# A change to a kernel

A Trainium2 kernel in raw Bass. Each change is traced through the code before it is run; then its result is given, and at the end why.

## The inputs

From the reference program:

~~~python
D_MODEL = 1024
BATCH = 1
SEQ = 1024
DEPTH = 1
DEC_BATCH = 8
DEC_SEQ = 1
PAST_LEN = 2048
PAGE_SIZE = 128
HEAD_DIM = 64
A_HEADS = 8
KV_HEADS = 2
GROUP = A_HEADS // KV_HEADS
CMP_STRIDE = 16
CMP_LEN = 2 * CMP_STRIDE
SEL_BLOCK = 64
N_SELECT = 16
WINDOW = 512
Q_BLOCK = 128
ATTN_SCALE = HEAD_DIM ** -0.5
B_HEADS = 8
B_DK = 128
B_DV = 64
HGRN_CHUNK = 32
D_FF = 4 * D_MODEL
DEEPNORM_ALPHA = (2.0 * DEPTH) ** 0.25
DEEPNORM_BETA = (8.0 * DEPTH) ** -0.25
LN_EPS = 1e-5
NEG = -1e30
FORCE = 1e6
Q_A = A_HEADS * HEAD_DIM
KV_A = 2 * KV_HEADS * HEAD_DIM
GATE_A = 3 * A_HEADS
Q_B = B_HEADS * B_DK
F_B = B_HEADS * B_DK
I_B = B_HEADS * B_DV
G_B = B_HEADS * B_DV
MERGE = 2 * D_MODEL
SPLITS = (Q_A, KV_A, KV_A, KV_A, GATE_A, Q_B, F_B, I_B, G_B, MERGE)
D_IN = Q_A + 3 * KV_A + GATE_A + Q_B + F_B + I_B + G_B + MERGE
kernel_name = 'nsa_hgrn2_deepnorm_hybrid_step'
~~~

The reference program's inputs, by name, type and shape:

~~~text
x_prompt: float32 [1, 1024, 1024]
x_sample: float32 [8, 1, 1024]
cache_cmp_kv: float32 [1, 160, 128, 2, 2, 64]
cache_sel_kv: float32 [1, 160, 128, 2, 2, 64]
cache_win_kv: float32 [1, 8, 512, 2, 2, 64]
state_hgrn: float32 [1, 8, 8, 128, 64]
page_table: int32 [8, 16]
w_in: float32 [1, 1024, 6424]
cmp_w: float32 [1, 2, 32, 64, 64]
cmp_pos: float32 [1, 2, 32, 64]
hgrn_lb_logits: float32 [2, 1024]
hgrn_norm_g: float32 [1, 64]
w_br_a: float32 [1, 512, 1024]
w_br_b: float32 [1, 512, 1024]
w_out: float32 [1, 1024, 1024]
ln1_g: float32 [1, 1024]
ln1_b: float32 [1, 1024]
w_up: float32 [1, 1024, 4096]
w_down: float32 [1, 4096, 1024]
ln2_g: float32 [1, 1024]
ln2_b: float32 [1, 1024]
~~~

## The kernel

This version passes the check below. Parts that the changes do not touch are left out, as marked.

~~~python
from contextlib import ExitStack
import numpy as np
import concourse.bass as bass
from concourse import mybir
F32 = mybir.dt.float32
F32R = mybir.dt.float32r
BF16 = mybir.dt.bfloat16
I32 = mybir.dt.int32
U32 = mybir.dt.uint32
ALU = mybir.AluOpType
ACT = mybir.ActivationFunctionType
AX = mybir.AxisListType
P = 128
D = 1024
KD = D // P
SEQ = 1024
NQ = SEQ // P
NB = 8
T = SEQ + NB
HD = 64
# ... lines 21 to 23 left out
STRIDE = 16
NCMP_P = SEQ // STRIDE
# ... lines 26 to 43 left out
CONSTS = {}
def constants():
# ... lines 46 to 73 left out
    at, out = 0, []
# ... lines 75 to 94 left out
class Steps:
    def __init__(self, eng, sem):
        self.eng, self.sem, self.n = eng, sem, 0
    def __call__(self, ins):
        ins.then_inc(self.sem, 1)
        self.n += 1
        self.eng.wait_ge(self.sem, self.n)
def hybrid_step(nc, x_p, x_s, c_cmp, c_sel, c_win, state, table, w_in, cmp_w, cmp_pos, lb_logits, norm_g,
                w_br_a, w_br_b, w_out, ln1_g, ln1_b, w_up, w_down, ln2_g, ln2_b, consts, kpos, dbias, before_d,
                y_p, y_s_out, cmp_p, sel_p, win_p, hg_p, cmp_s, sel_s, win_s, hg_s):
    with ExitStack() as ctx:
# ... lines 106 to 111 left out
        def const(name, rows=P):
            at, n = CONSTS[name]
            return K[0:rows, at:at + n]
        ident = const("ident")
        at, n = CONSTS["cmpmask"]
        masks = sb("masks", [P, at + n], BF16)
        def mask(name, i=0, n=P):
            at = CONSTS[name][0] + i * n
            return masks[:, at:at + n]
# ... lines 121 to 123 left out
        aT = sb("aT", [P, 4, T])
# ... lines 125 to 128 left out
        arena_at = (nc.sbuf_base + 31) // 32 * 32
        arena = sb("arena", [P, ARENA])
        PS = ctx.enter_context(nc.psum_tensor("PS", [P, 8, 512], F32))
        def rounded(name, base, at, *dims):
            assert base + 4 * (at + int(np.prod(dims))) <= arena_at + 4 * ARENA
            return nc.alloc_sbuf_tensor_at(name, [P, *dims], F32R, offset=base + 4 * at)
        def view(at, *dims, rows=P):
            n = int(np.prod(dims))
            assert at + n <= ARENA, (at, n)
            v = arena[0:rows, at:at + n]
            names = "abcd"[:len(dims)]
            if len(dims) > 1:
                v = v.rearrange(f"p ({' '.join(names)}) -> p {' '.join(names)}",
                                **{names[i]: dims[i] for i in range(1, len(dims))})
            return v
# ... lines 144 to 148 left out
        small = view(o, 64); o += 64
# ... lines 150 to 152 left out
        o_kept = o = (o + 7) // 8 * 8
        hA = view(o, 10, T); o += 10 * T
        kvtok = view(o, NQ, 768); o += NQ * 768
        o_kc = o; o += 2 * NCMP_P
        vcN = view(o, 2, HD, rows=NCMP_P); o += 2 * HD
        o_k = o; o += 4 * SEQ
        hG = view(o, T, rows=24)
        cmpT = view(o, 4, NCMP_P, rows=HD)
        cmpK = view(o + 256, 4, NCMP_P, rows=HD)
        posrow = arena[64:65, o:o + SEQ + 2 * NCMP_P]
        PT = [view(o, 2, 512)]
        o += SEQ + 2 * NCMP_P
# ... lines 165 to 171 stand in the diff
        xhA = rounded("x_high_att", arena_at, o_kvtok, KD, T)
        xl = rounded("x_low", xT_at, 0, KD, T)
        whA = rounded("w_high_att", arena_at, o_kvtok + KD * T, 2, KD, P)
# ... lines 175 to 185 stand in the diff
        xt_ps, xt_act, xt_dve = sem("xt_turned"), sem("xt_copied_act"), sem("xt_copied_dve")
        w_in_s = [sem(f"w_loaded{i}") for i in range(WR)]
        u_ps, u_act = sem("unit_chunk_ready"), sem("unit_chunk_copied")
        wh_act, wl_dve = sem("weight_high_parts"), sem("weight_low_parts")
        x_dve, x_pool = sem("x_whole_again_dve"), sem("x_whole_again_pool")
# ... lines 191 to 193 left out
        cp_ps, cp_act, cp_dve = sem("cmp_parts_ready"), sem("cmp_copied_act"), sem("cmp_steps_dve")
        kc_act, kc_dve = sem("compressed_k_high"), sem("compressed_k_low")
        ka_act, ka_dve, ka_pool, pos_in = sem("k_high_staged"), sem("k_low_staged"), sem("positions_staged"), sem("positions_loaded")
        q_s, ss_ps, e_act, m_dve, p_dve, q_row = (sem("q_staged"), sem("scores_ready"), sem("exp_done"), sem("max_done"),
                                      sem("probs_scaled"), sem("slope_row_set"))
        dch = sem("dve_steps")
        t_ps, t_act, t_dve, pv_ps, o_act = (sem("probs_turned"), sem("probs_copied_act"), sem("probs_copied_dve"),
# ... lines 201 to 203 left out
        wv = w_in[0].rearrange("(k p) c -> p k c", p=P)
        wv = (wv[:, 0:4], wv[:, 4:8])
        units = [(wv, C_QA + P * i, P, hA[:, i, :], ACT.Copy) for i in range(10)]
        units += [(wv, C_GLA, 24, hG, ACT.Sigmoid)]
        NU_ATT = len(units)
# ... lines 209 to 219 stand in the diff
                return [(0, P * b, P, P * b) for b in range(i + 1)]
            lo = max(0, i - 4)
            return [(1, P * b, P, P * (b - lo)) for b in range(lo, i + 1)] + [(2, 0, NCMP_P, 640)]
        def groups(j):
            bl = blocks(j)
            return [bl[:4]] + ([bl[4:]] if len(bl) > 4 else [])
        first_group = [0]
        second_groups = [0]
        for j in range(NJ):
            first_group.append(first_group[-1] + len(groups(j)))
            second_groups.append(second_groups[-1] + len(groups(j)) - 1)
        def evacuations(gr):
# ... lines 232 to 238 stand in the diff
        raww = view(o - 4096, NB, 4, P)
        ktd = view(o, 2, 512); o += 1024
        Prow = view(o, NSEL + NWIN + NCMP_S, rows=NROW)
        rk1 = view(o, NBLK_S, NBLK_S, rows=16)
        rk2 = view(o + NBLK_S * NBLK_S, NBLK_S, NBLK_S, rows=16)
# ... lines 244 to 264 left out
        before = view(o, NBLK_S, NBLK_S, rows=16)
        acc8 = view(o_kept + 4096, 2, P)
# ... lines 267 to 392 left out
        def _(sp):
# ... lines 394 to 401 left out
            sp.dma_start(posrow, kpos).then_inc(pos_in, 16)
# ... lines 403 to 412 left out
            for c in range(2):
                for part in range(2):
                    sp.dma_start(cw2[:, c, :, HD * part:HD * (part + 1)],
                                 cmp_w[0, c, STRIDE * part:STRIDE * (part + 1)].rearrange(
                                     "(q two) d e -> (two d) q e", two=2)).then_inc(cw_in, 16)
# ... lines 418 to 513 left out
        def split_product(pe, out, wh, wlow, xh, xlow):
            tiles = len(wh)
# ... lines 516 to 519 left out
        def split_high(act, n, dst):
            m = units[n][2]
            act.wait_ge(w_in_s[n % WR], 32 * (n // WR + 1))
            act.activation(dst[:, :, 0:m], wring[:, n % WR, :, 0:m], ACT.Copy).then_inc(wh_act, 1)
# ... lines 524 to 546 left out
        def _(pe):
# ... lines 548 to 564 left out
            for t in range(NQ + 1):
# ... lines 566 to 569 left out
                for j in range(6):
                    mm = pe.transpose(PS[0:n, bank + j // 4, P * (j % 4):P * (j % 4 + 1)],
                                      hA[:, 4 + j, P * t:P * t + n], ident)
                    if j == 3:
                        mm.then_inc(kt_ps, 1)
                pe.transpose(PS[0:n, bank + 1, 256:280], hG[0:24, P * t:P * t + n], ident[0:24, 0:24]).then_inc(kt_ps, 1)
            pe.wait_ge(cw_in, 16 * 16)
            pe.wait_ge(kt_dve, 3 * (NQ + 1))
            for c in range(2):
                for g in range(2):
                    for l in range(STRIDE):
                        mm = pe.matmul(PS[:, 4 + g, c * NCMP_P:(c + 1) * NCMP_P],
                                       cw64[HD * g:HD * (g + 1), c, l, :],
                                       hA[HD * g:HD * (g + 1), 4 + c, l:SEQ:STRIDE],
# ... lines 584 to 587 left out
                                   cpos[:, c, q:q + 1], start=(q == 0), stop=(q == 15))
            mm.then_inc(cp_ps, 1)
            pe.wait_ge(cp_dve, 3)
            for g in range(2):
                mm = pe.transpose(PS[0:NCMP_P, 3, HD * g:HD * (g + 1)], cmpK[:, 2 + g, :], ident[0:HD, 0:HD])
            mm.then_inc(cp_ps, 1)
# ... lines 594 to 611 stand in the diff
                g = h // 4
                if not wc:
                    spans = [(0, g, k0, min(512, P * (i + 1) - k0), k0) for k0 in range(0, P * (i + 1), 512)]
                else:
                    lo, n = P * max(0, i - 4), P * min(i + 1, 5)
                    spans = [(1, g, lo + k0, min(512, n - k0), k0) for k0 in range(0, n, 512)]
# ... lines 618 to 634 stand in the diff
                h, i, wc = job(j)
                if gi == 0:
                    pe.wait_ge(p_dve, j + 1)
                    if j >= 1:
                        pe.wait_ge(t_act, j)
                else:
                    if second_groups[j] >= 1:
                        pe.wait_ge(t_dve, second_groups[j])
# ... lines 643 to 668 stand in the diff
            for j in range(NJ + 1):
                if j + 2 < NJ:
                    scores(j + 2)
# ... lines 672 to 680 stand in the diff
            pe.matmul(PS[:, 7, 0:NB], const("pagespread", PAGES), tabf, start=True, stop=True).then_inc(pe_r, 1)
            pe.matmul(PS[0:NROW, 6, 0:24], const("ownT", NB), gates[0:NB, NQ, :], start=True, stop=True).then_inc(pe_r, 1)
            def cmp_turn(n):
                pe.wait_ge(raw_in[n % 2], 16 * (n // 2 + 1))
                for a, (c, par, q) in enumerate((c, par, q) for c in range(2) for par in range(2) for q in range(4)):
                    if a % 4 == 0 and n >= 1:
                        pe.wait_ge((cx_act, cx_dve)[c], 4 * (n - 1) + 2 * (par + 1))
                    at = 256 * (2 * q + par) + P * c
                    mm = pe.transpose(PS[:, a // 4, P * (a % 4):P * (a % 4 + 1)], raw[:, n % 2, at:at + P], ident)
# ... lines 690 to 704 left out
            for n in range(18):
# ... lines 706 to 709 left out
                if n >= 3 and n % 2:
                    b = (n - 3) // 2
                    pe.wait_ge(kv_d, b + 1)
                    pe.transpose(PS[:, 4 + 2 * (b % 2), 256:384], vct[:, b % 2, :], ident).then_inc(vc_ps, 1)
# ... lines 714 to 719 left out
            pe.matmul(PS[0:16, 1, 0:NCMP_S], const("gsum", NROW), P_cmp, start=True, stop=True).then_inc(pe_r, 1)
            pe.wait_ge(rank_s, 1)
            pe.matmul(PS[0:NROW, 6, 0:NBLK_S], const("gspread", 16), blkm[:, 3, :], start=True, stop=True).then_inc(pe_r, 1)
# ... lines 723 to 772 left out
            for b in range(NB):
                cols, r0 = slice(8 * b, 8 * b + 8), 32 * (b % 4)
# ... lines 775 to 817 left out
            for h in range(HG):
# ... lines 819 to 850 left out
                for t in range(NQ):
                    out = PS[:, bank, DV * t:DV * (t + 1)]
                    pe.matmul(out, atm[:, t, :], vt[:, t, DV * h:DV * (h + 1)], start=True, stop=False,
                              skip_group_check=True)
# ... lines 855 to 879 left out
            for s in range(NM):
                i, ci = s // 3, s % 3
                c0, cn = CHUNKS[ci]
# ... lines 883 to 886 left out
                for ab in range(2):
# ... lines 888 to 892 left out
                    split_product(pe, PS[:, 4 * (s % 2) + ab, 0:cn], [whM[:, 2 * (i % 2) + ab, k] for k in range(KD)],
                                  [wl[:, n % WR, k] for k in range(KD)], [xhM[:, k, c0:c0 + cn] for k in range(KD)],
                                  [xl[:, k, c0:c0 + cn] for k in range(KD)]).then_inc(g_ps, 1)
# ... lines 896 to 930 left out
            def up(i):
                n = U_U + i
                pe.wait_ge(wl_dve, SPLITS_U + i + 1)
                for ci, (c0, cn) in enumerate(CHUNKS):
# ... lines 935 to 937 left out
                    split_product(pe, unit_out(x, P, cn), [whM[:, i % 2, k] for k in range(KD)],
                                  [wl[:, n % WR, k] for k in range(KD)], [x1h[:, k, c0:c0 + cn] for k in range(KD)],
                                  [xl[:, k, c0:c0 + cn] for k in range(KD)]).then_inc(u_ps, 1)
            def down(g):
# ... lines 942 to 944 left out
                for t in range(NQ + 1):
                    tk = slice(P * t, P * t + toks(t))
                    for half in range(2):
                        d, cols = 18 * g + 2 * t + half, slice(512 * half, 512 * (half + 1))
                        if d >= 3:
                            pe.wait_ge(dn_dve, d - 2)
                        split_product(pe, PS[0:toks(t), 5 + d % 3, :], [u[:, j, 1, tk] for j in range(2)],
                                      [u[:, j, 0, tk] for j in range(2)], [wdh[:, j, cols] for j in range(2)],
                                      [w[:, j, cols] for j in range(2)]).then_inc(dn_ps, 1)
# ... lines 954 to 960 left out
        def _(act):
            act.wait_ge(c_in, 16)
            act.activation(masks[:, :], K[:, 0:masks.shape[1]], ACT.Copy).then_inc(mk_act, 1)
            for t in range(NQ + 1):
# ... lines 965 to 967 left out
                for half in range(2):
                    act.wait_ge(xt_ps, 2 * t + half + 1)
                    act.activation(xhA[:, 4 * half:4 * half + 4, P * t:P * t + n],
                                   PS[:, 2 * (t % 2) + half, :].rearrange("p (j n) -> p j n", j=4)[:, :, 0:n], ACT.Copy
                                   ).then_inc(xt_act, 1)
            def unit_copy(n):
                v, c, m, dst, fn = units[n]
                for ci, (c0, cn) in enumerate(CHUNKS):
                    act.wait_ge(u_ps, 3 * n + ci + 1)
                    act.activation(dst[0:m, c0:c0 + cn], unit_out(3 * n + ci, m, cn), fn).then_inc(u_act, 1)
            for n in range(NU_ATT):
                if 1 <= n < NU_ATT - 1:
# ... lines 980 to 1025 stand in the diff
            act.activation(kc1[0:HD, :, :], cmpK[:, 0:2, :], ACT.Copy).then_inc(kc_act, 1)
            exp(0)
# ... lines 1028 to 1049 stand in the diff
                act.wait_ge(dc_ps, 2 * b + 2)
                if b >= 1:
                    act.wait_ge(kv_d, b)
                act.activation(tmp1, PS[HD:P, 4 + 2 * (b % 2):6 + 2 * (b % 2), 0:256].rearrange(
                    "p c (g n) -> p c g n", g=2), ACT.Copy).then_inc(kv_a, 1)
            for n in range(16):
                for s in range(2):
# ... lines 1057 to 1059 left out
                    for g in range(2):
                        act.activation(xt_of(n, 0, s, g), PS[HD * g:HD * (g + 1), s, :].rearrange("p (q n) -> p q n", q=4),
                                       ACT.Copy).then_inc(cx_act, 1)
# ... lines 1063 to 1068 left out
            ast(act.activation(P_cmp, P_cmp, ACT.Exp, bias=dsm[:, 0:1], accum_out=dsm[:, 3:4]))
            act.wait_ge(vc_s, NB)
            for m in range(16):
                act.wait_ge(raw_in[m % 2], 16 * ((m + 16) // 2 + 1))
                act.activation(vall[:, m // 2, 8 * (m % 2):8 * (m % 2) + 8, :],
                               raw[:, m % 2, :].rearrange("p (l c) -> p l c", l=8)[:, :, P:2 * P], ACT.Copy).then_inc(v_s, 1)
# ... lines 1075 to 1077 left out
                act.activation(ktd[:, 0, :], PS[:, 4, :], ACT.Copy).then_inc(d_act, 1)
            for b in range(NB):
                act.wait_ge(d_ps, 96 + b + 1)
                act.wait_ge(sc_ps, (31, 32)[b] if b < 2 else 33 + b - 1)
                act.activation(ktd[:, b % 2, :], PS[:, 4 + b % 2, :], ACT.Copy).then_inc(d_act, 1)
# ... lines 1083 to 1090 left out
            act.activation(lbt[:, 3, :], lbt[:, 3, :], ACT.Exp).then_inc(lb_act, 1)
            act.activation(lbt[:, 4, :], lbt[:, 4, :], ACT.Exp).then_inc(lb_act, 1)
# ... lines 1093 to 1109 left out
            def decay(h):
# ... lines 1111 to 1115 left out
                act.activation(lfb, lcb, ACT.Exp, scale=-1.0).then_inc(he, 1)
                act.wait_ge(he, 2 * h + 1)
                act.activation(lcb, lcb, ACT.Exp).then_inc(he, 1)
# ... lines 1119 to 1140 left out
            act.activation(xhM[:, 0, :], xT[:, 0, :], ACT.Copy).then_inc(xh_act, 1)
            for ab in range(2):
                split_high(act, U_M + ab, whM[:, ab])
            for k in range(1, KD):
                act.activation(xhM[:, k, :], xT[:, k, :], ACT.Copy).then_inc(xh_act, 1)
# ... lines 1146 to 1175 left out
            for i in range(F_FF // P):
# ... lines 1177 to 1179 left out
                for ci, (c0, cn) in enumerate(CHUNKS):
                    act.wait_ge(u_ps, 3 * (U_U + i - (U_U - U_M)) + ci + 1)
                    act.activation(uT[g % 2][:, i % 2, 0, c0:c0 + cn], unit_out(3 * i + ci, P, cn), ACT.Relu).then_inc(relu_act, 1)
                act.wait_ge(sq_dve, i + 1)
                act.activation(uR[g % 2][:, i % 2, 1, :], uT[g % 2][:, i % 2, 0, :], ACT.Copy).then_inc(uh_act, 1)
                if i + 2 < F_FF // P:
                    split_high(act, U_U + i + 2, whM[:, i % 2])
                if i % 2 == 1:
# ... lines 1188 to 1190 left out
                    act.activation(wdh[:, :, :], wdn[:, g % 2], ACT.Copy).then_inc(wdh_act, 1)
            rn = Steps(act, l2_r)
            for t in range(NQ + 1):
# ... lines 1194 to 1198 left out
                act.activation(x1[0:n, t, :], x1[0:n, t, :], ACT.Identity, scale=rstd2[0:n, t, 1:2],
                               bias=rstd2[0:n, t, 2:3]).then_inc(l2_n, 1)
        @block.vector
        def _(dve):
            for t in range(NQ + 1):
# ... lines 1204 to 1206 left out
                for half in range(2):
                    dve.wait_ge(xt_act, 2 * t + half + 1)
                    s = (slice(None), slice(4 * half, 4 * half + 4), slice(P * t, P * t + n))
                    dve.tensor_tensor(xl[s], PS[:, 2 * (t % 2) + half, :].rearrange("p (j n) -> p j n", j=4)[:, :, 0:n],
                                      xhA[s].bitcast(F32), ALU.subtract).then_inc(xt_dve, 1)
# ... lines 1212 to 1214 left out
            for k in range(5):
                dve.tensor_tensor(xT[:, k, :], xl[:, k, :].bitcast(F32), xhA[:, k, :].bitcast(F32), ALU.add).then_inc(x_dve, 1)
# ... lines 1217 to 1226 left out
            def low_k(g):
                for br in range(2):
                    k = hA[HD * g:HD * (g + 1), 6 + 2 * br, 0:SEQ]
                    dve.tensor_copy(k1[HD:P, br, g, :], k).then_inc(ka_dve, 1)
                    dve.wait_ge(ka_act, 2 * g + br + 1)
# ... lines 1232 to 1251 stand in the diff
            cps(dve.memset(cmpK[:, :, :], 0.0))
            for c in range(2):
                s = slice(2 * c, 2 * c + 2)
                ins = dve.scalar_tensor_tensor(
                    out=cmpK[:, s, 0:NCMP_P - 1],
                    in0=PS[0:HD, 4:6, c * NCMP_P:(c + 1) * NCMP_P - 1],
                    scalar=cb[0:HD, c:c + 1], in1=cmpT[:, s, 1:NCMP_P], op0=ALU.add, op1=ALU.add)
                if c:
                    cps(ins)
            dve.wait_ge(cp_ps, 2)
            cps(dve.tensor_copy(vcN, PS[0:NCMP_P, 3, 0:P].rearrange("p (g e) -> p g e", g=2)))
# ... lines 1263 to 1268 stand in the diff
                steps.n += 1
# ... lines 1270 to 1276 stand in the diff
                    ins = dve.tensor_reduce(nm[:, 1:2], sc[:, 640:704], AX.X, ALU.max, negate=True)
                    if i == 0:
                        steps(ins)
                        steps(dve.tensor_scalar(nm[:, 1:2], nm[:, 1:2], 1e29, None, ALU.min))
                    else:
                        mark(ins)
                dve.tensor_reduce(nm[:, 0:1], sc[:, 0:n], AX.X, ALU.max, negate=True).then_inc(m_dve, 1)
            def scale(j):
                h, i, wc = job(j)
                dve.wait_ge(e_act, exps(j))
                sm = small[:, 16 * (j % 4):16 * (j % 4) + 16]
                w = 2 if wc else 1
                if wc and i == 0:
                    steps(dve.tensor_scalar(sm[:, 5:6], sm[:, 5:6], 1e-30, None, ALU.max))
# ... lines 1291 to 1309 stand in the diff
            maxima(1)
            scale(0)
            for j in range(NJ):
                if j + 2 < NJ:
                    maxima(j + 2)
                if j + 1 < NJ:
                    scale(j + 1)
# ... lines 1317 to 1324 stand in the diff
            for g in range(2):
                for r in range(4):
                    h = 4 * g + r
                    dve.tensor_scalar(qf[HD * g:HD * (g + 1), h:h + 72 * (NB - 1) + 1:72],
                                      hA[HD * (h % 2):HD * (h % 2 + 1), h // 2, SEQ:T], HD ** -0.5, None, ALU.mult)
            dve.tensor_copy(knew[:, 0, :], hA[:, 6, SEQ:T])
            dve.tensor_copy(knew[:, 1, :], hA[:, 8, SEQ:T])
# ... lines 1332 to 1336 left out
            for half in range(2):
                dve.wait_ge(pe_r, 1)
                dve.tensor_scalar(idx[:, half, :], PS[:, 7, 0:NB], 16.0, const("half")[:, half:half + 1],
                                  ALU.mult, ALU.add).then_inc(ix_s, 1)
            dve.wait_ge(pe_r, 2)
            rs(dve.tensor_tensor(g64, PS[0:NROW, 6, 0:24],
                                 const("headsel", NROW).unsqueeze(2).to_broadcast([NROW, 8, 3]), ALU.mult))
            rs(dve.tensor_reduce(grow[:, 0:3], g64.rearrange("p (h c) -> p c h", c=3), AX.X, ALU.add))
            dve.memset(kcd[:, :, NCMP_S - 1:NCMP_S], 0.0)
            ds(dve.memset(vct[:, :, NCMP_S - 1:NCMP_S], 0.0))
            def blocks_of(b):
# ... lines 1348 to 1350 left out
                for c in range(2):
                    for g in range(2):
                        dst = kcd[:, b, :] if c == 0 else vct[:, b % 2, :]
                        ins = dve.scalar_tensor_tensor(
                            out=dst[HD * g:HD * (g + 1), 0:NCMP_S - 1],
                            in0=PS[0:HD, 4 + 2 * (b % 2) + c, NCMP_S * g:NCMP_S * (g + 1) - 1],
                            scalar=cb[0:HD, c:c + 1], in1=tmp1[:, c, g, 1:NCMP_S], op0=ALU.add, op1=ALU.add)
                ins.then_inc(kv_d, 1)
# ... lines 1359 to 1460 left out
            def turned_out(h):
                for s in (9, 10):
                    i = wstep(h, s)
                    dve.wait_ge(w_ps, i + 1)
                    c0 = 512 * (s - 9)
# ... lines 1466 to 1468 left out
            def prepare(h):
# ... lines 1470 to 1480 left out
                dve.tensor_tensor_scan(lcb, const("fresh"), lfb, 0.0, ALU.mult, ALU.add).then_inc(hs, 1)
# ... lines 1482 to 1491 left out
            for h in range(HG):
                if h >= 1 and h % 2 == 0:
                    turned_out(h - 1)
                for s in (2, 3):
                    i = wstep(h, s)
                    dve.wait_ge(w_ps, i + 1)
                    for j in range(4):
                        ins = dve.copy_predicated(atm[:, 4 * (s - 2) + j, :], maskb, PS[:, 5 + i % 3, P * j:P * (j + 1)])
                    ins.then_inc(w_dve, 1)
                for c in range(NCH):
# ... lines 1502 to 1505 left out
                    if c == 0:
                        ins = dve.tensor_copy(Sb[:, 0, :], Ub[:, 0, :])
                    else:
                        ins = dve.scalar_tensor_tensor(out=Sb[:, c, :], in0=Sb[:, c - 1, :], scalar=dec[:, c:c + 1],
                                                       in1=Ub[:, c, :], op0=ALU.mult, op1=ALU.add)
                    ins.then_inc(s_s, 1)
# ... lines 1512 to 1519 left out
                dve.tensor_reduce(hsm[:, 0:8], sqb, AX.X, ALU.add).then_inc(lb_s, 1)
# ... lines 1521 to 1554 left out
            def x_low(k):
                dve.wait_ge(xh_act, k + 1)
                dve.tensor_tensor(xl[:, k, :], xT[:, k, :], xhM[:, k, :].bitcast(F32), ALU.subtract).then_inc(xl_dve, 1)
# ... lines 1558 to 1562 left out
            for s in range(NM):
                i, ci = s // 3, s % 3
                c0, cn = CHUNKS[ci]
# ... lines 1566 to 1576 left out
            def norm(t, done):
# ... lines 1578 to 1585 left out
                dve.tensor_tensor(y, y, lng[0:n, 1, :], ALU.add).then_inc(done, 1)
            def x1_low(t):
                for half in range(2):
                    dve.wait_ge(xt1_act, 2 * t + half + 1)
                    at = (slice(None), slice(4 * half, 4 * half + 4), slice(P * t, P * t + toks(t)))
                    dve.tensor_tensor(xl[at], PS[:, 4 + 2 * (t % 2) + half, :].rearrange("p (j n) -> p j n", j=4)[:, :, 0:toks(t)],
                                      x1h[at].bitcast(F32), ALU.subtract).then_inc(x1l_dve, 1)
            dve.wait_ge(ln_in, 32)
            for t in range(NQ + 1):
# ... lines 1595 to 1597 left out
                dve.scalar_tensor_tensor(out=x1[0:n, t, :], in0=xr[0:n, t % 2, :], scalar=ALPHA,
                                         in1=PS[0:n, 2 * (t % 2):2 * (t % 2) + 2, :].rearrange("p a n -> p (a n)"),
                                         op0=ALU.mult, op1=ALU.add).then_inc(f_dve, 1)
# ... lines 1601 to 1617 left out
            def hidden_low(i):
                g = i // 2
                dve.wait_ge(uh_act, i + 1)
                dve.tensor_tensor(uR[g % 2][:, i % 2, 0, :], uT[g % 2][:, i % 2, 0, :],
                                  uR[g % 2][:, i % 2, 1, :].bitcast(F32), ALU.subtract).then_inc(ul_dve, 1)
# ... lines 1623 to 1631 left out
            def shift(t):
                dve.wait_ge(l2_g, t + 1)
                y = x1[0:toks(t), t, :]
                dve.tensor_tensor(y, y, lng[0:toks(t), 1, :], ALU.add).then_inc(y_s, 1)
            for g in range(NG + 1):
# ... lines 1637 to 1644 left out
                else:
                    for t in range(NQ + 1):
# ... lines 1647 to 1651 left out
                        for half in range(2):
# ... lines 1653 to 1657 left out
                            dve.tensor_tensor(y, y, PS[0:n, 5 + d % 3, :], ALU.add).then_inc(dn_dve, 1)
# ... lines 1659 to 1663 left out
                if g < NG:
                    dve.wait_ge(wdh_act, g + 1)
                    dve.tensor_tensor(wdl[:, g % 2], wdn[:, g % 2], wdh[:, :, :].bitcast(F32), ALU.subtract
                                      ).then_inc(wdl_dve, 1)
            shift(NQ - 1)
            shift(NQ)
        @block.gpsimd
        def _(pool):
            pool.wait_ge(u_ps, 3 * NU_ATT)
            pool.wait_ge(xt_dve, 2 * (NQ + 1))
            for k in range(5, KD):
# ... lines 1675 to 1686 stand in the diff
                b, half = (n % 16) // 2, n % 2
                if n >= 2:
                    pool.wait_ge(d_ps, 4 * (n - 1) if n <= 17 else 64 + 2 * (n - 17))
                if n >= 18:
                    pool.wait_ge(v_s, n - 17)
# ... lines 1692 to 1735 left out
~~~

## The check

Each version is built for the chip and then run in the instruction-level simulator with its race detector on. The run must end, and the outputs must be finite and agree with the reference within bounds. A version can fail by a data race, a semaphore race, a deadlock, NaN or inf, wrong values, a read of memory that it has not written, or a refusal by the build. The simulator fills memory that was never written with NaN and refuses most reads of bytes that still belong to an earlier tile. The race detector takes semaphore waits and drains, with what follows from them, as order. Queue order serves between TensorE's matmuls and transposes, except in the row-tile case below; on another engine it does not order a compute instruction's write after an earlier compute instruction's read, whatever the distance. It also counts as data races, when nothing orders them, two engines on one PSUM bank and 32-partition quadrant, reads included; two matmuls from different row tiles of one tiling mode into one bank and quadrant; and two Pool instructions in which different Q7 cores both read or both write the same 16 partitions, the cores being counted from each operand's start partition. A wait on an engine's compute instruction covers its earlier compute instructions. Most reads of SBUF or PSUM bytes last written under another tensor's name are refused, padding included.

## Change 1, to the kernel above

~~~diff
--- before.py
+++ after.py
@@ -165,7 +165,7 @@
         o_q = o; o += 2 * SEQ
         cw64 = view(o, 2, STRIDE, P)
         xs = view(o + SEQ, 3, D)
-        PT += [view(o, 2, 512)]; o += SEQ
+        PT += [view(o, 2, 512), view(o_kept + 5 * T, 2, 512)]; o += SEQ
         o_q1 = o; o += SEQ
         pr = view(o, 2, SEQ); o += 2 * SEQ
         o_kvtok = o_kept + 10 * T
@@ -175,11 +175,11 @@
         wl = rounded("w_low", wring_at, 0, WR, KD, P)
         k1 = rounded("k_high_twice", arena_at, o_k, 2, 2, SEQ)
         k2 = [[rounded(f"k_low{br}{g}", arena_at, o_kept + tile * T, SEQ) for g, tile in enumerate(tiles)]
-              for br, tiles in enumerate(((7, 4), (9, 5)))]
+              for br, tiles in enumerate(((7, 6), (9, 8)))]
         kc1 = rounded("kc_high_twice", arena_at, o_kc, 2, NCMP_P)
         kc2 = rounded("kc_low", arena_at, o, 2, NCMP_P)
         q1 = [rounded("q_high_low0", arena_at, o_q, SEQ), rounded("q_high_low1", arena_at, o_q1, SEQ)]
-        q2 = [rounded("q_high0", arena_at, o_q + SEQ, SEQ), rounded("q_high1", arena_at, o_kept + 6 * T, SEQ)]
+        q2 = [rounded("q_high0", arena_at, o_q + SEQ, SEQ), rounded("q_high1", arena_at, o_kept + 4 * T, SEQ)]
         ph = sem("phase_done")
         c_in, mk_act = sem("consts_loaded"), sem("masks_ready")
         x_in = [sem(f"x_in{i}") for i in range(3)]
@@ -209,11 +209,11 @@
         CHUNKS = [(T // 3 * i, T // 3) for i in range(3)]
         def unit_out(x, m, cn):
             return PS[0:m, x % 5, 0:cn]
-        heads = [(h, i) for h in range(8) for i in range(NQ)]
-        NJ = 2 * len(heads)
+        NJ = 16 * NQ
+        NOUT = 4 * NQ
         def job(j):
-            h, i = heads[j // 2]
-            return h, i, j % 2
+            pair, i, wc, two = j // 32, j // 4 % NQ, j // 2 % 2, j % 2
+            return 2 * pair + two, i, wc
         def blocks(j):
             h, i, wc = job(j)
             if not wc:
@@ -232,7 +232,7 @@
             full = sum(n == P for _, _, n, _ in gr)
             return [(P, 0, P * full)] * (full > 0) + [(NCMP_P, P * full, P * (full + 1))] * (full < len(gr))
         def exps(j):
-            return 3 * (j // 2) + (1 if j % 2 == 0 else 3)
+            return 6 * (j // 4) + (1, 2, 4, 6)[j % 4]
         NSEL, NWIN = PAST + 1, WINDOW + 1
         o = o_kept
         raw = view(o, 2, 8 * 256); o += 2 * 8 * 256
@@ -594,18 +594,18 @@
             def scores(j):
                 h, i, wc = job(j)
                 if j % 16 == 0:
-                    pe.wait_ge(q_s, 2 * (h + 1))
-                    pe.wait_ge(q_row, 2 * (h + 1))
+                    pe.wait_ge(q_s, 4 * (j // 16 + 1))
+                    pe.wait_ge(q_row, 4 * (j // 16 + 1))
                 if j % 64 == 0:
                     pe.wait_ge(ka_act, 2 * (h // 4 + 1))
                     pe.wait_ge(ka_dve, 4 * (h // 4 + 1))
-                    pe.wait_ge(ka_pool, 2 * (h // 4 + 1))
+                    pe.wait_ge(ka_pool, (2, 5)[h // 4])
                 if j == 0:
                     pe.wait_ge(mk_act, 1)
-                if j == 1:
+                if j == 2:
                     pe.wait_ge(kc_act, 1)
                     pe.wait_ge(kc_dve, 2)
-                    pe.wait_ge(ka_pool, 5)
+                    pe.wait_ge(ka_pool, 3)
                 if j >= 2:
                     pe.wait_ge(e_act, exps(j - 2))
                 qa, qb = q1[h % 2][:, P * i:P * (i + 1)], q2[h % 2][0:65, P * i:P * (i + 1)]
@@ -618,17 +618,17 @@
                 n = spans[-1][3] + spans[-1][4]
                 adds = [(n - P, mask("causal"))] + ([(0, mask("winlow"))] if wc and i >= 4 else [])
                 for br, g, k0, n, col in spans:
-                    out = PS[:, 2 * wc + col // 512, col % 512:col % 512 + n]
+                    out = PS[:, 2 * (j % 2) + col // 512, col % 512:col % 512 + n]
                     pe.matmul(out, qa, k1[:, br, g, k0:k0 + n], start=True, stop=False)
                     mine = [(c, m) for c, m in adds if col <= c < col + n]
                     mm = pe.matmul(out, qb, k2[br][g][0:65, k0:k0 + n], start=False, stop=True)
                     for c, m in mine:
-                        mm = pe.matmul(PS[:, 2 * wc + c // 512, c % 512:c % 512 + P], mask("ident"), m, start=False,
+                        mm = pe.matmul(PS[:, 2 * (j % 2) + c // 512, c % 512:c % 512 + P], mask("ident"), m, start=False,
                                        stop=True, skip_group_check=True)
                 if wc:
-                    pe.matmul(PS[:, 3, 128:128 + NCMP_P], qa, kc1[:, g, :], start=True, stop=False)
-                    mm = pe.matmul(PS[:, 3, 128:128 + NCMP_P], qb, kc2[0:65, g, :], start=False, stop=True)
-                    mm = pe.matmul(PS[:, 3, 128:128 + NCMP_P], mask("ident"), mask("cmpmask", i, NCMP_P), start=False, stop=True,
+                    pe.matmul(PS[:, 2 * (j % 2) + 1, 128:128 + NCMP_P], qa, kc1[:, g, :], start=True, stop=False)
+                    mm = pe.matmul(PS[:, 2 * (j % 2) + 1, 128:128 + NCMP_P], qb, kc2[0:65, g, :], start=False, stop=True)
+                    mm = pe.matmul(PS[:, 2 * (j % 2) + 1, 128:128 + NCMP_P], mask("ident"), mask("cmpmask", i, NCMP_P), start=False, stop=True,
                                    skip_group_check=True)
                 mm.then_inc(ss_ps, 1)
             def turn(j, gi):
@@ -643,26 +643,25 @@
                 for b, (br, k0, n, col) in enumerate(groups(j)[gi]):
                     mm = pe.transpose(PS[0:n, 4 + gi, P * b:P * (b + 1)], pr[:, j % 2, col:col + n], ident)
                 mm.then_inc(t_ps, 1)
-            def pv(j, gi):
-                h, i, wc = job(j)
-                g = h // 4
-                if gi == 0:
-                    pe.wait_ge(t_act, j + 1)
-                    if j % 2 == 0 and j >= 4:
-                        pe.wait_ge(o_act, j // 2 - 1)
-                else:
-                    pe.wait_ge(t_dve, second_groups[j] + 1)
-                last_g = gi == len(groups(j)) - 1
-                for b, (br, k0, n, col) in enumerate(groups(j)[gi]):
+            def pv(n):
+                h, i, wc = job(2 * n)
+                g, j1 = h // 4, 2 * n + 1
+                pe.wait_ge(t_act, j1 + 1)
+                pe.wait_ge(t_dve, second_groups[j1 + 1])
+                if wc == 0 and n >= 4:
+                    pe.wait_ge(o_act, n // 2 - 1)
+                bl = blocks(2 * n)
+                for b, (br, k0, r, col) in enumerate(bl):
                     if br == 2:
                         v = vcN[:, g, :]
                     else:
                         at = 384 + 256 * br + HD * g
                         v = kvtok[:, k0 // P, at:at + HD]
-                    first = wc == 0 and gi == 0 and b == 0
-                    last = wc == 1 and last_g and b == len(groups(j)[gi]) - 1
-                    mm = pe.matmul(PS[HD * (h % 2):HD * (h % 2 + 1), 6 + i % 2, 0:P], v[0:n, :], PT[j % 2][0:n, gi, P * b:P * (b + 1)],
-                                   start=first, stop=last)
+                    for two in range(2):
+                        mm = pe.matmul(PS[HD * two:HD * (two + 1), 6 + i % 2, 0:P], v[0:r, :],
+                                       PT[(2 * n + two) % 3][0:r, b // 4, P * (b % 4):P * (b % 4 + 1)],
+                                       start=(wc == 0 and b == 0), stop=(wc == 1 and b == len(bl) - 1),
+                                       skip_group_check=True)
                 mm.then_inc(pv_ps, 1)
             scores(0)
             scores(1)
@@ -672,9 +671,8 @@
                 if j < NJ:
                     for gi in range(len(groups(j))):
                         turn(j, gi)
-                if j >= 1:
-                    for gi in range(len(groups(j - 1))):
-                        pv(j - 1, gi)
+                if j >= 2 and j % 2 == 0:
+                    pv(j // 2 - 1)
             pe.drain().then_inc(ph, 1)
             pe.wait_ge(ph, 3)
             pe.wait_ge(dve_r, 1)
@@ -980,46 +978,46 @@
                     act.wait_ge(u_ps, 3 * n)
                     split_high(act, n + 1, whA[:, (n + 1) % 2])
                 unit_copy(n)
-            def stage_q(h):
-                if h >= 2:
-                    act.wait_ge(ss_ps, 16 * (h - 1))
-                q = hA[HD * (h % 2):HD * (h % 2 + 1), h // 2, 0:SEQ]
-                act.activation(q1[h % 2][HD * (h % 2):HD * (h % 2 + 1), :], q, ACT.Copy, scale=HD ** -0.5).then_inc(q_s, 1)
-                if h == 1:
-                    act.wait_ge(ka_dve, 8)
-                act.activation(q2[h % 2][0:HD, :], q, ACT.Copy, scale=HD ** -0.5).then_inc(q_s, 1)
+            def stage_q(n):
+                cols = slice(512 * (n % 2), 512 * (n % 2 + 1))
+                if n >= 2:
+                    act.wait_ge(ss_ps, 16 * (n - 1))
+                for two in range(2):
+                    q = hA[HD * two:HD * (two + 1), n // 2, cols]
+                    act.activation(q1[two][HD * two:HD * (two + 1), cols], q, ACT.Copy, scale=HD ** -0.5).then_inc(q_s, 1)
+                    act.activation(q2[two][0:HD, cols], q, ACT.Copy, scale=HD ** -0.5).then_inc(q_s, 1)
             def stage_k(g):
                 for br in range(2):
                     act.activation(k1[0:HD, br, g, :], hA[HD * g:HD * (g + 1), 6 + 2 * br, 0:SEQ], ACT.Copy
                                    ).then_inc(ka_act, 1)
             act.wait_ge(kt_ps, 2 * (NQ + 1))
             stage_k(0)
-            stage_q(0)
             act.wait_ge(cp_ps, 1)
             act.wait_ge(kt_ps, 2 * (NQ + 1))
             act.activation(cmpT.rearrange("p (c g) n -> p g c n", c=2),
                            PS[HD:P, 4:6, 0:2 * NCMP_P].rearrange("p g (c n) -> p g c n", c=2), ACT.Copy
                            ).then_inc(cp_act, 1)
+            stage_q(0)
+            stage_q(1)
             def exp(j):
                 h, i, wc = job(j)
+                sc = PS[:, 2 * (j % 2):2 * (j % 2) + 2, :].rearrange("p a n -> p (a n)")
                 act.wait_ge(m_dve, j + 1)
                 if j >= 2:
                     act.wait_ge(t_ps, first_group[j - 1])
                 if not wc:
                     n = P * (i + 1)
-                    act.activation(pr[:, 0, 0:n], PS[:, 0:2, :].rearrange("p a n -> p (a n)")[:, 0:n], ACT.Exp,
+                    act.activation(pr[:, j % 2, 0:n], sc[:, 0:n], ACT.Exp,
                                    bias=small[:, 16 * (j % 4):16 * (j % 4) + 1],
                                    accum_out=small[:, 16 * (j % 4) + 4:16 * (j % 4) + 5]).then_inc(e_act, 1)
                 else:
                     for w, (c0, n) in enumerate(((0, P * min(i + 1, 5)), (640, NCMP_P))):
-                        act.activation(pr[:, 1, c0:c0 + n], PS[:, 2:4, :].rearrange("p a n -> p (a n)")[:, c0:c0 + n],
-                                       ACT.Exp, bias=small[:, 16 * (j % 4) + w:16 * (j % 4) + w + 1],
+                        act.activation(pr[:, j % 2, c0:c0 + n], sc[:, c0:c0 + n], ACT.Exp, bias=small[:, 16 * (j % 4) + w:16 * (j % 4) + w + 1],
                                        accum_out=small[:, 16 * (j % 4) + 4 + w:16 * (j % 4) + 5 + w]).then_inc(e_act, 1)
             def out(n):
-                h, i = heads[n]
-                act.wait_ge(pv_ps, first_group[2 * n + 2])
-                act.activation(aT[HD * (h % 2):HD * (h % 2 + 1), h // 2, P * i:P * (i + 1)],
-                               PS[HD * (h % 2):HD * (h % 2 + 1), 6 + i % 2, 0:P], ACT.Copy).then_inc(o_act, 1)
+                pair, i = n // NQ, n % NQ
+                act.wait_ge(pv_ps, 2 * n + 2)
+                act.activation(aT[:, pair, P * i:P * (i + 1)], PS[:, 6 + i % 2, 0:P], ACT.Copy).then_inc(o_act, 1)
             act.wait_ge(kt_ps, 2 * (NQ + 1))
             act.wait_ge(cp_ps, 2)
             act.wait_ge(cp_dve, 4)
@@ -1028,22 +1026,22 @@
             exp(1)
             for j in range(NJ):
                 act.wait_ge(t_ps, first_group[j] + 1)
-                if j >= 2:
-                    act.wait_ge(pv_ps, first_group[j - 1])
+                if j >= 3:
+                    act.wait_ge(pv_ps, (j - 3) // 2 + 1)
                 ev = evacuations(groups(j)[0])
                 for e, (r, c0, c1) in enumerate(ev):
-                    ins = act.activation(PT[j % 2][0:r, 0, c0:c1], PS[0:r, 4, c0:c1], ACT.Copy)
+                    ins = act.activation(PT[j % 3][0:r, 0, c0:c1], PS[0:r, 4, c0:c1], ACT.Copy)
                     if e == len(ev) - 1:
                         ins.then_inc(t_act, 1)
                 if j + 2 < NJ:
                     exp(j + 2)
-                if j % 2 == 0 and j >= 2:
-                    out(j // 2 - 1)
+                if j % 4 == 2 and j >= 6:
+                    out(j // 4 - 1)
                 if j == 2:
                     stage_k(1)
-                if j % 16 == 4 and j // 16 + 1 < 8:
-                    stage_q(j // 16 + 1)
-            out(len(heads) - 1)
+                if j % 16 == 4 and j // 16 + 2 < 8:
+                    stage_q(j // 16 + 2)
+            out(NOUT - 1)
             act.drain().then_inc(ph, 1)
             act.wait_ge(ph, 3)
             def part1(b):
@@ -1232,20 +1230,20 @@
                     dve.wait_ge(ka_dve, 4 * g + 2 * br + 1)
                     dve.tensor_tensor(k2[br][g][0:HD, :], k, k1[HD * g:HD * (g + 1), br, g, :].bitcast(F32), ALU.subtract
                                       ).then_inc(ka_dve, 1)
-            def slope_row(h):
-                if h >= 2:
-                    dve.wait_ge(ss_ps, 16 * (h - 1))
-                if h == 1:
-                    dve.wait_ge(ka_act, 4)
-                dve.tensor_scalar(q2[h % 2][64:65, :], const("fresh")[64:65, :], 0.0, 2.0 ** -(h + 1), ALU.mult, ALU.add
-                                  ).then_inc(q_row, 1)
-                dve.wait_ge(q_s, 2 * h + 1)
-                at, to = slice(HD * (h % 2), HD * (h % 2 + 1)), slice(HD * (1 - h % 2), HD * (2 - h % 2))
-                dve.scalar_tensor_tensor(out=q1[h % 2][to, :], in0=hA[at, h // 2, 0:SEQ], scalar=HD ** -0.5,
-                                         in1=q1[h % 2][at, :].bitcast(F32), op0=ALU.mult, op1=ALU.subtract).then_inc(q_row, 1)
+            def slope_row(n):
+                cols = slice(512 * (n % 2), 512 * (n % 2 + 1))
+                if n >= 2:
+                    dve.wait_ge(ss_ps, 16 * (n - 1))
+                for two in range(2):
+                    dve.tensor_scalar(q2[two][64:65, cols], const("fresh")[64:65, cols], 0.0, 2.0 ** -(2 * (n // 2) + two + 1),
+                                      ALU.mult, ALU.add).then_inc(q_row, 1)
+                    dve.wait_ge(q_s, 4 * n + 2 * two + 1)
+                    at, to = slice(HD * two, HD * (two + 1)), slice(HD * (1 - two), HD * (2 - two))
+                    dve.scalar_tensor_tensor(out=q1[two][to, cols], in0=hA[at, n // 2, cols], scalar=HD ** -0.5,
+                                             in1=q1[two][at, cols].bitcast(F32), op0=ALU.mult, op1=ALU.subtract
+                                             ).then_inc(q_row, 1)
             dve.wait_ge(kt_ps, 2 * (NQ + 1))
             low_k(0)
-            slope_row(0)
             cps = Steps(dve, cp_dve)
             dve.wait_ge(cp_act, 1)
             cps(dve.tensor_copy(cb[:, 0:2], PS[0:HD, 2, 0:2]))
@@ -1263,6 +1261,8 @@
             dve.tensor_copy(kc1[HD:P, :, :], cmpK[:, 0:2, :]).then_inc(kc_dve, 1)
             dve.wait_ge(kc_act, 1)
             dve.tensor_tensor(kc2[0:HD, :, :], cmpK[:, 0:2, :], kc1[0:HD, :, :].bitcast(F32), ALU.subtract).then_inc(kc_dve, 1)
+            slope_row(0)
+            slope_row(1)
             steps = Steps(dve, dch)
             def mark(ins):
                 ins.then_inc(dch, 1)
@@ -1270,7 +1270,7 @@
             def maxima(j):
                 h, i, wc = job(j)
                 dve.wait_ge(ss_ps, j + 1)
-                sc = PS[:, 2 * wc:2 * wc + 2, :].rearrange("p a n -> p (a n)")
+                sc = PS[:, 2 * (j % 2):2 * (j % 2) + 2, :].rearrange("p a n -> p (a n)")
                 nm = small[:, 16 * (j % 4):16 * (j % 4) + 4]
                 n = P * (i + 1) if not wc else P * min(i + 1, 5)
                 if wc:
@@ -1291,19 +1291,19 @@
                 steps(dve.reciprocal(sm[:, 8:8 + w], sm[:, 4:4 + w]))
                 gt = gates[:, i, 3 * h:3 * h + 3]
                 if wc:
-                    mark(dve.tensor_scalar(pr[:, 1, 640:704], pr[:, 1, 640:704], sm[:, 9:10], gt[:, 0:1], ALU.mult, ALU.mult))
+                    mark(dve.tensor_scalar(pr[:, j % 2, 640:704], pr[:, j % 2, 640:704], sm[:, 9:10], gt[:, 0:1], ALU.mult, ALU.mult))
                 n = P * (i + 1) if not wc else P * min(i + 1, 5)
-                dve.tensor_scalar(pr[:, wc, 0:n], pr[:, wc, 0:n], sm[:, 8:9], gt[:, 1 + wc:2 + wc], ALU.mult, ALU.mult
+                dve.tensor_scalar(pr[:, j % 2, 0:n], pr[:, j % 2, 0:n], sm[:, 8:9], gt[:, 1 + wc:2 + wc], ALU.mult, ALU.mult
                                   ).then_inc(p_dve, 1)
             def second(j):
                 if len(groups(j)) < 2:
                     return
                 dve.wait_ge(t_ps, first_group[j] + 2)
-                if j >= 2:
-                    dve.wait_ge(pv_ps, first_group[j - 1])
+                if j >= 3:
+                    dve.wait_ge(pv_ps, (j - 3) // 2 + 1)
                 ev = evacuations(groups(j)[1])
                 for e, (r, c0, c1) in enumerate(ev):
-                    ins = dve.tensor_copy(PT[j % 2][0:r, 1, c0:c1], PS[0:r, 5, c0:c1])
+                    ins = dve.tensor_copy(PT[j % 3][0:r, 1, c0:c1], PS[0:r, 5, c0:c1])
                     if e == len(ev) - 1:
                         ins.then_inc(t_dve, 1)
             maxima(0)
@@ -1317,8 +1317,8 @@
                 second(j)
                 if j == 2:
                     low_k(1)
-                if j % 16 == 4 and j // 16 + 1 < 8:
-                    slope_row(j // 16 + 1)
+                if j % 16 == 4 and j // 16 + 2 < 8:
+                    slope_row(j // 16 + 2)
             ds = Steps(dve, dst2)
             ds(dve.memset(qbd[:, :, :], 0.0))
             qf = qbd.rearrange("p b r -> p (b r)")
@@ -1675,12 +1675,14 @@
                 pool.tensor_tensor(xT[:, k, :], xl[:, k, :].bitcast(F32), xhA[:, k, :].bitcast(F32), ALU.add).then_inc(x_pool, 1)
             pool.wait_ge(pos_in, 16)
             pool.wait_ge(kt_ps, 2 * (NQ + 1))
-            for g in range(2):
-                if g:
-                    pool.wait_ge(cp_ps, 1)
-                for br in range(2):
-                    pool.tensor_copy(k2[br][g][64:65, :], posrow[:, 0:SEQ]).then_inc(ka_pool, 1)
+            for br in range(2):
+                pool.tensor_copy(k2[br][0][64:65, :], posrow[:, 0:SEQ]).then_inc(ka_pool, 1)
             pool.tensor_copy(kc2[64:65, :, :], posrow[:, SEQ:].rearrange("a (g n) -> a g n", g=2)).then_inc(ka_pool, 1)
+            pool.wait_ge(ka_act, 4)
+            pool.wait_ge(ka_dve, 8)
+            pool.wait_ge(ka_pool, 2)
+            for br in range(2):
+                pool.tensor_copy(k2[br][1][64:65, :], k2[br][0][64:65, :].bitcast(F32)).then_inc(ka_pool, 1)
             pool.wait_ge(ix_s, 2)
             for n in range(32):
                 src = (c_cmp if n < 16 else c_sel)[0].rearrange("n (r l) c g d -> (n r) (l c g d)", l=8)
~~~

### Trace

1. The hunks in order.
   - PT gains a third slot at hA tile 5.
   - k2 for g=1 moves to tiles 6 and 8, and q2[1] moves to tile 4.
   - `job`, `exps` and `NOUT` renumber 128 jobs so that two heads alternate inside one query tile.
   - `scores` changes its waits on q_s, q_row, ka_pool and kc, and its bank pair becomes `2 * (j % 2)`.
   - `pv` handles two jobs at once in banks 6/7, pv_ps counts pairs, and the PE loop calls it on even j.
   - `stage_q(n)` works on half-sequences and is issued after cp_ps. `exp` and `out` are reindexed.
   - The ACT loop uses PT slot j%3, new pv_ps waits and `stage_q(j // 16 + 2)`.
   - `slope_row(n)` changes in the same way, with n=0,1 issued after kc2, and DVE `maxima`, `scale` and `second` are reindexed.
   - Pool copies the position row of g=1 from k2[br][0].

2. Does the new layout overwrite live data? Tile 4 and tile 5 are read by the cmp matmuls (`hA[..., 4 + c, l:SEQ:STRIDE]`) and by the transposes. ACT writes q2[1] after `act.wait_ge(cp_ps, 1)`, and DVE writes row 64 after `cp_ps, 2`. PT[2] is first written at j=2, later than both. cw64 spans PT[1], q1[1] and pr, and the same waits cover it. Later, `knew` reads hA tiles 6 and 8 only at columns SEQ:T, while k2 has SEQ elements. These accesses are ordered.

3. Does k2[.][1] destroy the K that `low_k(1)` reads? low_k(1) reads partitions 64..127 of tile 6 and writes partitions 0..63, and group 0 has been read by then (`ka_act` 2, same-engine ka_dve). Partition 64 is written by Pool after `ka_act` 4 and `ka_dve` 8, which are the last reads of it. Pool's source row was written under k2[br][0]'s own name, and `ka_pool, 2` is waited. Closed.

4. ka_pool counts: two for g=0, kc2 makes 3, g=1 makes 5. scores(0) waits 2, scores(2) waits 3, and scores(64) has h=4 and waits 5. posrow shares bytes with PT[0]. ACT writes PT[0] after t_ps 1, and the PE issues scores(2) before turn(0), so ka_pool 3 and kc_dve 2 precede it. The counts agree.

5. Startup: ACT issues stage_k(0), the cmpT copy, then stage_q(0) and stage_q(1). Neither has a ss_ps wait, because n<2. That gives q_s = 8. DVE waits kc_act, then slope_row(0) needs q_s 1 and 3, and slope_row(1) needs 5 and 7, giving q_row = 8. scores(0) wants 4 and 4. Startup proceeds.

6. PSUM in the job loop: scores(j) writes banks 2(j%2) and 2(j%2)+1 after `e_act, exps(j - 2)`. exps(0..7) = 1, 2, 4, 6, 7, 8, 10, 12, which matches one increment for wc=0 and two for wc=1. exp(j) follows m_dve j+1, so maxima(j) has read the bank too. pv(n) writes 64-partition halves of bank 6 + i%2, and each half has its own start flag in its own quadrants. No conflict appears.

7. PT slots: j=3 reuses slot 0 and waits pv_ps 1, which pv(0) posts on the PE at j=2 after turn(2). pv(0) needs t_act 2, which ACT has posted at j=1. j=4 also waits pv_ps 1 ((4-3)//2+1 = 1). These trips advance.

8. Can the refill of q be satisfied where it is issued? The ACT loop has `if j % 16 == 4 and j // 16 + 2 < 8: stage_q(j // 16 + 2)`. At j=4 this is stage_q(2), which begins `act.wait_ge(ss_ps, 16 * (n - 1))`, so ss_ps ≥ 16. The value is right for the buffer: columns 0:512 serve jobs 0..15, and all sixteen scores must finish reading them. The question is whether the PE can finish scores(15) while ACT stands at j=4.

9. ACT at j=4 has issued exp(0), exp(1), and exp(j+2) for j=0..4, so exp(6) is the last. e_act can reach exps(6) = 10. On the PE, scores(8) waits `e_act, exps(6)` = 10 and can run. scores(9) waits exps(7) = 12, which needs exp(7), issued by ACT only at its j=5. ss_ps is raised once per scores call by `mm.then_inc(ss_ps, 1)`, so after scores 0..8 it stands at most at 9. ACT needs 16.

10. Could another engine or count raise ss_ps? The printed lines increment it only in `scores`. The PE queue is stopped inside scores(9) at the latest, so nothing behind it runs. DVE has the same shape: at j=4 it has issued maxima(6), scale(5) and second(4), then enters slope_row(2) with `dve.wait_ge(ss_ps, 16 * (n - 1))`, also 16. DVE therefore never issues maxima(7), so m_dve stops at 7, and exp(7) would need 8. Two engines wait on the PE while the PE waits on ACT.

11. Did the old numbering avoid this? The old j=4 called stage_q(1), which had no ss_ps wait. The old j=20 called stage_q(2), needing ss_ps 16, long since reached with scores two ahead. The new code keeps the trigger but calls the helper one index further on, so the wait asks for 16 when about 9 is possible. The ACT queue is strict FIFO in the Trainium skill's PSUM page, so exp(7) cannot pass the blocked wait.

12. Does anything fail before j=4? exp(2) waits t_ps first_group[1] = 1, so turn(0) has read pr[:,0]. `low_k(1)` at DVE j=2 gets ka_act 3 and 4 from stage_k(1) at ACT j=2. Pool's g=1 wait is met by then. Each PE trip through j=3 has its p_dve from scale(j) at DVE j-1. No earlier stop or unordered pair was found.

13. Weighing: the layout, Pool and PSUM changes hold in the printed lines. The refill wait at j=4 is unsatisfiable on every schedule, with ACT and DVE wanting ss_ps 16 while the PE cannot pass scores(9) without exp(7). The forecast is a run that stops in the attention loop with these three engines waiting on each other.

Verdict before the run: it deadlocks (chance of passing: 2 in 100).

### Result

The version deadlocked.

~~~text
DeadlockException: Deadlock detected!
simulate(): machine quiescent with 21 timeline(s) still parked — deadlock:
  core 0 I-13052: parked on SemWait { wait: SyncWait { sync_type: semaphore, id: 134, ant_name: Some("scores_ready"), wait_mode: sem_ge_imm, wait_value: Some(16), wait_reg: None }, receive_overhead_ns: 8 }
  core 0 I-15558: parked on SemWait { wait: SyncWait { sync_type: semaphore, id: 134, ant_name: Some("scores_ready"), wait_mode: sem_ge_imm, wait_value: Some(16), wait_reg: None }, receive_overhead_ns: 7 }
[cut]
~~~

## Trying a fix

Steps 8 to 11 found it. Both printed parks, I-13052 and I-15558, want "scores_ready" at 16, the first waits of `stage_q(2)` and `slope_row(2)`; the other timelines are cut. Each refill must keep that wait but run one block later, at j=20, on both engines.

~~~diff
--- before.py
+++ after.py
@@ -1040,6 +1040,6 @@
                 if j == 2:
                     stage_k(1)
-                if j % 16 == 4 and j // 16 + 2 < 8:
-                    stage_q(j // 16 + 2)
+                if j % 16 == 4 and 1 <= j // 16 < 7:
+                    stage_q(j // 16 + 1)
             out(NOUT - 1)
             act.drain().then_inc(ph, 1)
@@ -1318,6 +1318,6 @@
                 if j == 2:
                     low_k(1)
-                if j % 16 == 4 and j // 16 + 2 < 8:
-                    slope_row(j // 16 + 2)
+                if j % 16 == 4 and 1 <= j // 16 < 7:
+                    slope_row(j // 16 + 1)
             ds = Steps(dve, dst2)
             ds(dve.memset(qbd[:, :, :], 0.0))
~~~

At j=20 ACT and DVE refill n=2 with 22 scores already posted, and `maxima(22)` precedes DVE's wait for q_s. The trips j=20 to 100 supply n=2 to 7, each before `scores(16 * n)` asks for 4(n+1). The count wanted stays 16(n-1), so the buffer stays guarded. PT, pv_ps and o_act counts recount well. What remains is a left-out line: a use of `heads`, or bytes under `kc2`, which Pool now writes without waiting for cp_ps. Chance of passing: 83 in 100.

The patched version passed the check.

The pass confirms that delaying both refills removes the deadlock, and that the bytes under `kc2` and any left-out use of `heads` raise no fault. It was not run on a chip. The patch cures the fault and leaves the reuse wait intact; it gives up only the earlier trigger. "22 scores already posted" is false: `maxima(22)` waits for ss_ps 23. The `kc2` and `heads` risks were guesses at left-out lines. Neither hunk was tested alone.

## Why change 1 failed

The rule comes from the code: no increment that a wait needs may depend on an instruction behind that wait in the same queue. Before the change, `stage_q(1)` and `slope_row(1)` at j=4 had no wait for ss_ps, and the count wanted at j=20 was already reached. A chip would hang too: the PSUM page gives ScalarE and VectorE strict FIFO queues. Not run on a chip.

The trace in hindsight. The forecast of a deadlock was right. Steps 8 and 9 decided it, and step 11 correctly compared the old schedule.

Step 10 is false in "the PE waits on ACT": the PE's first unmet wait is in turn(6), p_dve 7, which DVE owes through scale(6), issued at its j=5. Its bound "inside scores(9) at the latest" holds, and so does the count of 9. The wait behind it in turn(6), t_act 6, is owed by ACT at its j=5, so the PE would need ACT next.

The patched version keeps the layout, Pool copy, PSUM banks and PT rotation examined in steps 2 to 7. Its pass agrees with their closures for the simulator only. No second fault showed.

To carry over. When a change alters which buffer generation a staging call refills at a given loop trip, compare the count its reuse wait demands with the furthest count the producer can reach while every instruction behind that wait, in each queue that holds it, stays unissued.
